# Two modulated convolution and recurrent mixing layers, then attention and product-key memory

A Trainium2 kernel in Tile, and a series of changes to it. Each change is traced through the code, then its result is given.

The activations sit in SBUF as `x`, 128 partitions by 8 chunks by 256 tokens, and `layer` runs twice before a third block. Each fp32 weight unit is loaded by the sync queue, split by `Stream` into a high and a low float32r tile, and used, mostly by `three`, as three matmuls that accumulate in PSUM. The banks come from three tags: two "mm" slots, two "aux" slots and four "acc" slots. Side work such as the `ada` generators, which fill eight columns of `mods[l]` per part, waits in `bgq` or `fillq`, and `bg` or `fill` advances it between matmul units; one `bg` call spends credit against the cost that each step yields. Tile derives the semaphores from the order in which the code reads and writes each tile, so a read is ordered only behind writes that stand before it in that order.

## The inputs

The reference program's inputs, by name, type and shape:

~~~text
x: float32 [1, 256, 1024]
c: float32 [1, 1024]
w_ada: float32 [2, 1024, 6144]
b_ada: float32 [2, 6144]
g_pre_mix: float32 [2, 1024]
g_post_mix: float32 [2, 1024]
g_pre_mlp: float32 [2, 1024]
g_post_mlp: float32 [2, 1024]
w_in: float32 [2, 1024, 4096]
w_conv_m: float32 [2, 4, 1024]
b_conv_m: float32 [2, 1024]
w_q: float32 [2, 4, 256, 256]
w_k: float32 [2, 4, 256, 256]
w_v: float32 [2, 4, 256, 256]
w_gates: float32 [2, 3072, 8]
b_gates: float32 [2, 8]
g_mh: float32 [2, 1024]
w_dw: float32 [2, 31, 1024]
b_dw: float32 [2, 1024]
g_cn: float32 [2, 1024]
b_cn: float32 [2, 1024]
w_out: float32 [2, 2048, 1024]
w_ff1: float32 [2, 1024, 4096]
w_ff2: float32 [2, 4096, 1024]
mem_2: float32 [1, 256, 1024]
rel_bias_2: float32 [32, 16]
g_mix_2: float32 [1, 1024]
w_in_2: float32 [1, 1024, 6704]
w_pool_grp_2: float32 [1, 4, 128, 128]
pool_scale_2: float32 [1, 512]
w_pool_out_2: float32 [1, 512, 1024]
w_cmp_k_2: float32 [1, 2048, 64]
w_cmp_v_2: float32 [1, 2048, 64]
pe_k_2: float32 [1, 32, 64]
pe_v_2: float32 [1, 32, 64]
w_nsa_out_2: float32 [1, 1024, 1024]
g_mem_2: float32 [1, 1024]
w_mem_kv_2: float32 [1, 1024, 1024]
w_x_out_2: float32 [1, 512, 1024]
w_o_2: float32 [1, 1024, 1024]
g_ffn_2: float32 [1, 1024]
w_peer_q_2: float32 [1, 1024, 2048]
peer_sub_keys_2: float32 [1, 8, 2, 128, 128]
peer_u_2: float32 [1, 16384, 1024]
peer_v_2: float32 [1, 16384, 1024]
g_final_2: float32 [1024]
~~~

## The kernel

This version passes the check below. Parts that the changes do not touch are left out, as marked.

~~~python
import math
from contextlib import ExitStack
import concourse.bass as bass
import concourse.tile as tile
from concourse import mybir
from concourse._compat import with_exitstack
F32 = mybir.dt.float32
F32R = mybir.dt.float32r
U32 = mybir.dt.uint32
AF = mybir.ActivationFunctionType
OP = mybir.AluOpType
PSUM = bass.MemoryType.PSUM
P = 128
T = 256
D = 1024
KC = 8
L1 = 2
N_B = 101
STORE = 72
EPS = 1e-6
COLS = {}
NCOL = 0
for _l in range(L1):
    for _n, _w in (("b_ada", 48), ("g_pre_mix", 8), ("g_post_mix", 8), ("g_pre_mlp", 8), ("g_post_mlp", 8),
                   ("b_conv_m", 8), ("g_mh", 8), ("b_dw", 8), ("g_cn", 8), ("b_cn", 8),
                   ("w_conv_m", 32), ("w_dw", 256), ("b_gi", 1), ("b_gf", 1)):
        COLS[_n, _l] = (NCOL, _w)
        NCOL += _w
# ... lines 29 to 31 left out
CONST = {}
NCONST = 0
# ... lines 34 to 36 left out
class Stream:
    RAW, HI, LO = 4, 4, 3
    def __init__(self, nc, pool):
        self.nc, self.pool = nc, pool
        self.units = []
        self.n_dma = self.n_hi = self.n_lo = self.n_use = 0
        self.raw, self.hi, self.lo = {}, {}, {}
        self.sub = nc.vector
    def add(self, ap):
        self.units.append(ap)
    def pump(self):
        nc, n = self.nc, len(self.units)
        while True:
            moved = False
            while self.n_dma < n and self.n_dma < self.n_lo + self.RAW:
                t = self.pool.tile([P, KC, P], F32, name="wraw", tag="wraw", bufs=self.RAW)
                nc.sync.dma_start(t, self.units[self.n_dma])
                self.raw[self.n_dma] = t
                self.n_dma += 1
                moved = True
            i = self.n_hi
            if i < self.n_dma and i < self.n_use + self.HI:
                self.hi[i] = self.pool.tile([P, KC, P], F32R, name="whi", tag="whi", bufs=self.HI)
                nc.scalar.copy(self.hi[i], self.raw[i])
                self.n_hi += 1
                moved = True
            i = self.n_lo
            if i < self.n_hi and i < self.n_use + self.LO:
                self.lo[i] = self.pool.tile([P, KC, P], F32R, name="wlo", tag="wlo", bufs=self.LO)
                self.sub.tensor_tensor(out=self.lo[i], in0=self.raw.pop(i), in1=self.hi[i].bitcast(F32),
                                       op=OP.subtract)
                self.n_lo += 1
                moved = True
            if not moved:
                break
    def next(self):
        self.pump()
        i = self.n_use
        assert i < self.n_lo
        self.n_use += 1
        return self.hi.pop(i), self.lo.pop(i)
@with_exitstack
def build(ctx: ExitStack, tc: tile.TileContext, A, out, stop=None):
    nc = tc.nc
    ctx.enter_context(tc.manual_schedule())
    ADA = 3.0
    const = ctx.enter_context(tc.tile_pool(name="const", bufs=1))
    wp = ctx.enter_context(tc.tile_pool(name="wp", bufs=1))
    act = ctx.enter_context(tc.tile_pool(name="act", bufs=11))
    sm = ctx.enter_context(tc.tile_pool(name="sm", bufs=2))
    ps = ctx.enter_context(tc.tile_pool(name="ps", bufs=1, space=PSUM))
    dram = ctx.enter_context(tc.tile_pool(name="dram", bufs=1, space=bass.MemoryType.DRAM))
    b1_stack = ExitStack()
    b1 = b1_stack.enter_context(tc.tile_pool(name="b1", bufs=1))
    def big(name, shape=(P, KC, T), dt=F32):
        return act.tile(list(shape), dt, name=name, tag="act")
    def small(name, n=T, bufs=2):
        return sm.tile([P, n], F32, name=name, tag=name, bufs=bufs)
    def mm_bank():
        return ps.tile([P, 512], F32, name="mm", tag="mm", bufs=2)
    def aux_bank():
        return ps.tile([P, 512], F32, name="aux", tag="aux", bufs=2)
    def acc_bank():
        return ps.tile([P, 512], F32, name="acc", tag="acc", bufs=4)
# ... lines 101 to 103 left out
    cols = const.tile([P, NCOL], F32, name="cols")
    nc.sync.dma_start(cols, A["cols"])
    def col(name, l=None, i=0, n=1):
        o, w = COLS[(name, l)] if l is not None else COLS[name]
        return cols[:, o + i:o + i + n]
    x = const.tile([P, KC, T], F32, name="x")
    nc.sync.dma_start(x, A["xT"])
    cst = const.tile([P, NCONST], F32, name="cst")
    nc.sync.dma_start(cst, A["cst"])
    def cc(name, i=0, n=None):
        o, w = CONST[name]
        return cst[:, o + i:o + i + (n or w)]
    ident = cc("ident")
    eps = const.tile([P, 1], F32, name="eps")
    nc.gpsimd.memset(eps, EPS)
    ones = {}
    for d in (1, 128, 256):
        ones[d] = const.tile([P, P], F32, name=f"ones{d}")
        nc.gpsimd.memset(ones[d], 1.0 / d)
    table = [None]
    def tab(name):
        if table[0] != name:
            sc.preload_act_table_set(name)
            table[0] = name
    LNEXP, SILU, EXP = "natural_log_exp_and_others", "silu_and_others", "exp_and_others"
    pending = []
    def flush():
        while pending:
            pending.pop(0)()
    def split_chunk(src, hi, lo):
        sc.copy(hi, src)
        pending.append(lambda: ve.tensor_tensor(out=lo, in0=src, in1=hi.bitcast(F32), op=OP.subtract))
    later = []
    def run_later():
        while later:
            later.pop(0)()
    bgq, fillq = [], []
    credit = [0.0]
    def bg(budget):
        credit[0] += budget
        while bgq and credit[0] > 0:
            try:
                credit[0] -= next(bgq[0]) or 1.0
            except StopIteration:
                bgq.pop(0)
        if not bgq:
            credit[0] = 0.0
    def fill(n):
        while n > 0 and fillq:
            try:
                next(fillq[0])
                n -= 1
            except StopIteration:
                fillq.pop(0)
    def finish(g):
        for _ in g:
            pass
    ws = Stream(nc, wp)
    def three(o, hi, lo, rhs, start, stop):
        xh, xl = rhs
        mm(o, hi, xh, start=start, stop=False)
        mm(o, hi, xl, start=False, stop=False)
        mm(o, lo, xh, start=False, stop=stop)
    def unit(rhs, o, start, stop):
        flush()
        hi, lo = ws.next()
        for k in range(KC):
            three(o, hi[:, k, :], lo[:, k, :], rhs[k], start and k == 0, stop and k == KC - 1)
            if k == 3:
                run_later()
    def unit_pair(rhs, outs):
        flush()
        w = [ws.next() for _ in outs]
        for k in range(KC):
            for o, (hi, lo) in zip(outs, w):
                three(o, hi[:, k, :], lo[:, k, :], rhs[k], k == 0, k == KC - 1)
            if k == 3:
                run_later()
    def pairs(hi, lo):
        return [(hi[:, k, :], lo[:, k, :]) for k in range(KC)]
    def sum_acc(o, sq, k):
        mm(o[:, :T], ones[1], sq, start=k == 0, stop=k == KC - 1)
    def rstd_of(o):
        r = small("rs_r")
        tab(LNEXP)
        sc.activation(r, o[:, :T], AF.Ln, bias=eps, scale=1.0 / D)
        sc.activation(r, r, AF.Exp, scale=-0.5)
        return r
    def sumsq(src):
        o = aux_bank()
        for k in range(KC):
            q = small("sq", bufs=2)
            sc.activation(q, src[:, k, :], AF.Square)
            sum_acc(o, q, k)
        return o
    def modulated(src, o, scale, shift, pump=False):
        r = rstd_of(o)
        hi, lo = big("h_h", dt=F32R), big("h_l", dt=F32R)
# ... lines 202 to 213 left out
    def premod(l, g, isc):
        s = b1.tile([P, KC], F32, name="premod", tag="premod", bufs=2)
        ve.scalar_tensor_tensor(out=s, in0=mods[l][:, isc * 8:isc * 8 + 8], scalar=1.0, in1=col(g, l, n=8),
                                op0=OP.add, op1=OP.mult)
        return s
    def gated(l, g, igt):
        s = b1.tile([P, KC], F32, name="gated", tag="gated", bufs=2)
        ve.tensor_tensor(out=s, in0=mods[l][:, igt * 8:igt * 8 + 8], in1=col(g, l, n=8), op=OP.mult)
        return s
    def evict_y(o, y, k, gcol, so):
        q = small("sq", bufs=2)
        sc.activation(q, o, AF.Square)
        sc.activation(y[:, k, :], o, AF.Identity, scale=gcol[:, k:k + 1])
        later.append(lambda: sum_acc(so, q, k))
    def residual(y, so):
        run_later()
        r = rstd_of(so)
        fill(2)
        o = aux_bank()
        for k in range(KC):
            t = small("ta", bufs=3)
            ve.tensor_tensor(out=t, in0=y[:, k, :], in1=r, op=OP.mult)
            ve.tensor_tensor(out=x[:, k, :], in0=x[:, k, :], in1=t, op=OP.add)
            q = small("sq", bufs=2)
            sc.activation(q, x[:, k, :], AF.Square)
            sum_acc(o, q, k)
            if k % 2:
                fill(1)
        return o
    tab(SILU)
    csil = const.tile([P, KC], F32, name="csil")
    sc.activation(csil, col("c", n=8), AF.Silu)
    crep = const.tile([P, KC, 32], F32, name="crep")
    ve.tensor_copy(crep, csil[:, :, None].to_broadcast([P, KC, 32]))
    mods = [const.tile([P, 48], F32, name=f"mod{l}") for l in range(L1)]
    def ada(l, part, bank, ahead, eng):
        wt = {}
        def load(n):
            if n < 4:
                wt[n] = big("wada", (P, 2, D))
                eng.dma_start(wt[n], A["w_ada"][l, 2 * n * P:2 * (n + 1) * P, part * D:(part + 1) * D].rearrange(
                    "(a p) d -> p a d", a=2))
        for n in range(ahead):
            load(n)
        yield ADA
        o = bank()
        for n in range(4):
            w = wt.pop(n)
            for a in range(2):
                for g in range(4):
                    mm(o[32 * g:32 * g + 32, 0:T], crep[:, 2 * n + a, :], w[:, a, g * T:(g + 1) * T],
                       start=n == 0 and a == 0, stop=n == 3 and a == 1, tile_position=(0, 32 * g))
            load(n + ahead)
            yield ADA
        row = b1.tile([P, 512], F32, name="wide", tag="wide", bufs=3)
        sc.copy(row[:, 0:T], o[:, 0:T])
        yield 1.0
        tr = bank()
        for b in range(2):
            nc.tensor.transpose(tr[:, b * P:(b + 1) * P], row[:, b * P:(b + 1) * P], ident)
        m = mods[l][:, part * 8:(part + 1) * 8]
        src = tr[:, 0:T].rearrange("p (b g r) -> p g b r", b=2, g=4)[:, :, :, 0]
        ve.tensor_tensor(out=m.rearrange("p (g b) -> p g b", b=2), in0=src,
                         in1=col("b_ada", l, part * 8, 8).rearrange("p (g b) -> p g b", b=2), op=OP.add)
        yield 1.0
    rvd = dram.tile([16, 384], F32, name="rvd")
    def bias_rows():
        relx = b1.tile([33, 16], F32, name="relx")
        nc.gpsimd.memset(relx[32:33, :], -1e30)
        nc.sync.dma_start(relx[0:32, :], A["rel"])
        oh = b1.tile([P, 512], F32, name="wide", tag="wide", bufs=3)[0:33, 0:384]
        nc.sync.dma_start(oh, A["buckets"])
        o = aux_bank()
        mm(o[0:16, 0:384], relx, oh, start=True, stop=True)
        rv = b1.tile([P, 512], F32, name="wide", tag="wide", bufs=3)[0:16, 0:384]
        ve.tensor_copy(rv, o[0:16, 0:384])
        nc.gpsimd.dma_start(rvd, rv)
    memo = {}
    def memory_prep():
        mt = big("mem")
        nc.gpsimd.dma_start(mt, A["memT"])
        yield
        o = aux_bank()
        for k in range(KC):
            q = small("sq", bufs=2)
# ... lines 299 to 306 left out
        for k in range(KC):
            t = small("tb", bufs=3)
            ve.scalar_tensor_tensor(out=t, in0=mt[:, k, :], scalar=col("g_mem_2", i=k), in1=r, op0=OP.mult, op1=OP.mult)
            flush()
            split_chunk(t, hi[:, k, :], lo[:, k, :])
            if k % 2:
                yield
# ... lines 314 to 316 left out
    def memory_keys():
        for c in range(4):
            o = mm_bank()
            hi, lo = ws.next()
            for k in range(KC):
                three(o[:, :T], hi[:, k, :], lo[:, k, :], memo["h"][k], k == 0, k == KC - 1)
                if k % 2:
                    yield
            sc.copy(memo["kv"][:, 0, c, :], o[:, :T])
    def memory_values():
        outs = [mm_bank(), mm_bank()]
        for _ in token_major(memo["h"], outs, 4, 512):
            yield
        for s in range(2):
            sc.copy(memo["kv"][:, 1, 2 * s:2 * s + 2, :].rearrange("p a b -> p (a b)"), outs[s])
    def token_major(rhs, outs, n_units, n):
        per = 1024 // n
        for u in range(n_units):
            hi, lo = ws.next()
            h2 = hi.rearrange("p a b -> p (a b)")
            l2 = lo.rearrange("p a b -> p (a b)")
# ... lines 338 to 362 left out
        for j in range(P):
            if j + STORE < P:
                ws.add(A["pu"][j + STORE])
            ws.add(A["pv"][:, j, :].rearrange("i (c d) -> i c d", c=KC))
    apad = [b1.tile([P, 288], F32, name=f"apad{i}") for i in range(2)]
    xpad = [b1.tile([P, 3 + T], F32, name=f"xpad{i}") for i in range(3)]
    for t in apad + xpad:
        nc.gpsimd.memset(t, 0.0)
    cvd = [dram.tile([D, 288], F32, name=f"cvd{l}") for l in range(L1)]
    def layer(l, xo):
        h = modulated(x, xo, premod(l, "g_pre_mix", 1), mods[l][:, 0:8], l == 0)
        tab(SILU)
        wg = b1.tile([P, 24, 32], F32, name="wg", tag="wg", bufs=1)
        nc.gpsimd.dma_start(wg, A["wg"][l])
        if l == 0:
            bgq.extend(ada(0, n, acc_bank, 2, nc.gpsimd) for n in (2, 3, 4))
        else:
            bgq.extend(ada(1, n, acc_bank, 2, nc.gpsimd) for n in (2, 3, 4, 5))
        win = {}
        def conv_load(c):
            if c >= KC:
                return
            r = b1.tile([P, 4, 284], F32, name="cwin", tag="cwin", bufs=2)
            src = cvd[l][:, :]
            for j in range(4):
                nc.sync.dma_start(r[32 * j:32 * j + 32],
                                    bass.AP(tensor=src.tensor, offset=src.offset + c * P * 288 + j,
                                            ap=[[288, 32], [32 * 288, 4], [1, 284]]))
            t = b1.tile([P, 32, 32], F32, name="ctap", tag="ctap", bufs=2)
            nc.gpsimd.tensor_tensor(out=t, in0=col("w_dw", l, c * 32, 32)[:, :, None].to_broadcast([P, 32, 32]),
                                    in1=cc("diag")[:, None, :].to_broadcast([P, 32, 32]), op=OP.mult)
            win[c] = (r, t)
        def conv31(c):
            o = aux_bank()
            r, t = win.pop(c)
            for k in range(8):
                for g in range(4):
                    mm(o[32 * g:32 * g + 32, 0:T], t[:, g * 8 + k, :], r[:, g, 4 * k:4 * k + T], start=k == 0,
                       stop=k == 7, tile_position=(0, 32 * g))
                if k % 2:
                    yield
            conv_load(c + 2)
            sc.activation(cv[:, c, :], o[:, 0:T], AF.Identity, bias=col("b_dw", l, c), scale=0.5)
        def conv_norm(c2):
            mu = aux_bank()
            cp2 = cv[:, 2 * c2:2 * c2 + 2, :].rearrange("p a b -> p (a b)")
            mm(mu, ones[128], cp2, start=True, stop=True)
            ve.tensor_tensor(out=cp2, in0=cp2, in1=mu, op=OP.subtract)
            sq = b1.tile([P, 512], F32, name="wide", tag="wide", bufs=3)
            sc.activation(sq, cp2, AF.Square)
            yield
            mm(mu, ones[128], sq, start=True, stop=True)
            s2 = b1.tile([P, 512], F32, name="wide", tag="wide", bufs=3)
            tab(LNEXP)
            sc.activation(s2, mu, AF.Ln, bias=eps)
            sc.activation(s2, s2, AF.Exp, scale=-0.5)
            ve.tensor_tensor(out=cp2, in0=cp2, in1=s2, op=OP.mult)
            yield
        for c in range(KC):
            ob, oa = mm_bank(), mm_bank()
            if c == 0:
                unit_pair(h, [ob[:, :T], oa[:, :T]])
            else:
                unit(h, ob[:, :T], True, True)
            sg = small("sg")
            sc.activation(sg, ob[:, :T], AF.Tanh, scale=0.5)
            bg(1)
            if c:
                unit(h, oa[:, :T], True, True)
            ap = apad[c % 2]
            ve.scalar_tensor_tensor(out=ap[:, 30:286], in0=sg, scalar=1.0, in1=oa[:, :T], op0=OP.add, op1=OP.mult)
            nc.gpsimd.dma_start(cvd[l][c * P:(c + 1) * P, :], ap)
            bg(1)
        conv_load(0)
        conv_load(1)
        xms = {}
        xmh, xml = big("xm_h", dt=F32R), big("xm_l", dt=F32R)
        xch, xcl = big("xc_h", dt=F32R), big("xc_l", dt=F32R)
        def conv4(c):
            t = small("ta", bufs=3)
            xm = xms.pop(c)
            sc.activation(t, xm[:, 0:T], AF.Identity, scale=col("w_conv_m", l, c * 4), bias=col("b_conv_m", l, c))
            for k in range(1, 4):
                ve.scalar_tensor_tensor(out=t, in0=xm[:, k:k + T], scalar=col("w_conv_m", l, c * 4 + k), in1=t,
                                        op0=OP.mult, op1=OP.add)
            xc = small("tb", bufs=3)
            sc.activation(xc, t, AF.Silu)
            split_chunk(xc, xch[:, c, :], xcl[:, c, :])
        sz = big("sz")
        hg = b1.tile([P, KC], F32, name="hg", tag="hg", bufs=2)
        ve.tensor_scalar(hg, col("g_mh", l, n=8), 0.5, None, op0=OP.mult)
        for c in range(KC):
            o = mm_bank()
            unit(h, o[:, :T], True, True)
            xm = xms[c] = xpad[c % 3]
            sc.copy(xm[:, 3:], o[:, :T])
            split_chunk(xm[:, 3:], xmh[:, c, :], xml[:, c, :])
            if c:
                conv4(c - 1)
            bg(1)
            o = mm_bank()
            unit(h, o[:, :T], True, True)
            sc.activation(sz[:, c, :], o[:, :T], AF.Tanh, scale=0.5)
            sc.activation(sz[:, c, :], sz[:, c, :], AF.Identity, scale=hg[:, c:c + 1], bias=hg[:, c:c + 1])
            bg(1)
        conv4(KC - 1)
        bg(1000)
        cv = big("cv")
        for c in range(KC):
            bgq.append(conv31(c))
            if c % 2:
                bgq.append(conv_norm(c // 2))
        flush()
        v = big("v", (P, 2, 4, 256))
        vsum = b1.tile([P, 2, 4], F32, name="vsum", tag="vsum", bufs=1)
        for hp in range(2):
            hi, lo = ws.next()
            for j in range(2):
                hd = 2 * hp + j
                for s in range(2):
                    o = mm_bank()
                    for k in range(2):
                        xh = xmh[:, hd * 2 + k, s * P:(s + 1) * P]
                        xl = xml[:, hd * 2 + k, s * P:(s + 1) * P]
                        wi = (j * 2 + k) * 2
                        wh = hi[:, wi:wi + 2, :].rearrange("p a b -> p (a b)")
                        wl = lo[:, wi:wi + 2, :].rearrange("p a b -> p (a b)")
                        mm(o[:, :T], xh, wh, start=k == 0, stop=False)
# ... lines 491 to 494 left out
        def transpose_v(c2):
            o = aux_bank()
            for j in range(2):
                c = 2 * c2 + j
                for s in range(2):
                    nc.tensor.transpose(o[:, j * T + s * P:j * T + (s + 1) * P],
                                        v[:, s, c // 2, (c % 2) * P:(c % 2 + 1) * P], ident)
            ve.tensor_copy(vT[:, 2 * c2:2 * c2 + 2, :].rearrange("p a b -> p (a b)"), o)
        q, kk = big("q"), big("k")
        n = 0
        for dst in (q, kk):
            for hp in range(2):
                hi, lo = ws.next()
                for j in range(2):
                    hd = 2 * hp + j
                    for m in range(2):
                        o = mm_bank()
                        for k in range(2):
                            wi = (j * 2 + k) * 2 + m
                            three(o[:, :T], hi[:, wi, :], lo[:, wi, :],
                                  (xch[:, hd * 2 + k, :], xcl[:, hd * 2 + k, :]), k == 0, k == 1)
                        sc.copy(dst[:, hd * 2 + m, :], o[:, :T])
                transpose_v(n)
                n += 1
        go = aux_bank()
        for i in (4, 5, 2, 3, 0, 1):
            for g in range(4):
# ... lines 522 to 528 left out
        bg(1)
        gp = aux_bank()
        mm(gp[:, 0:T], cc("sel_f"), gsb, start=True, stop=True)
        mm(gp[:, T:], cc("sel_i"), gsb, start=True, stop=True)
        fg, ig, ft = rows[:, 1, :], rows[:, 2, :], rows[:, 3, :]
        bcum, rr, mx, emt = rows[:, 4, :], rows[:, 5, :], rows[:, 6, :], rows[:, 7, :]
        tab(LNEXP)
        sc.activation(ft, gp[:, 0:T], AF.Abs, bias=col("b_gf", l))
        sc.activation(ft, ft, AF.Exp, scale=-1.0)
        sc.activation(ft, ft, AF.Ln, bias=1.0)
        ve.tensor_scalar(fg, gp[:, 0:T], col("b_gf", l), 0.0, op0=OP.add, op1=OP.min)
        ve.tensor_scalar(ig, gp[:, T:], col("b_gi", l), None, op0=OP.add)
        ss = []
        def scores(hd):
            so = acc_bank()
            ss.append(so)
            for k in range(2):
                kc = hd * 2 + k
                mm(so[:, 0:T], kk[:, kc, 0:P], q[:, kc, :], start=k == 0, stop=k == 1)
            for k in range(2):
                kc = hd * 2 + k
                mm(so[:, T:384], kk[:, kc, P:], q[:, kc, P:], start=k == 0, stop=k == 1)
# ... lines 551 to 556 left out
        bg(2)
        rT = aux_bank()
        for s in range(2):
            nc.tensor.transpose(rT[:, s * P:(s + 1) * P], rr[:, s * P:(s + 1) * P], ident)
        ve.tensor_tensor_scan(mx, one_row, rr, 0.0, op0=OP.mult, op1=OP.max)
        negm = b1.tile([P, 512], F32, name="wide", tag="wide", bufs=3)[:, 0:384]
        ve.tensor_scalar(negm[:, 0:T], mx, -1.0, None, op0=OP.mult)
        ve.tensor_scalar(negm[:, T:], mx[:, P:], -1.0, None, op0=OP.mult)
        rc = b1.tile([P, 2, 4], F32, name="rc", tag="rc", bufs=1)
        ve.tensor_copy(rc, rT[:, 0:T].rearrange("p (s h r) -> p s h r", s=2, h=4)[:, :, :, 0])
        ve.tensor_tensor(out=emt, in0=bcum, in1=mx, op=OP.add)
        nv = b1.tile([P, 2, 4], F32, name="nv", tag="nv", bufs=1)
# ... lines 569 to 571 left out
        def weights(hd):
            wb = mm_bank()
            mm(wb[:, 0:384], cc("sel_b", hd * P, P), negm, start=True, stop=True)
            w = b1.tile([P, 384], F32, name="mw", tag="mw", bufs=2)
            tab(LNEXP)
            sc.activation(w[:, 0:T], wb[:, 0:T], AF.Exp, bias=rc[:, 0, hd:hd + 1])
            sc.activation(w[:, T:], wb[:, T:384], AF.Exp, bias=rc[:, 1, hd:hd + 1])
            for o in (0, T):
                nc.gpsimd.affine_select(w[:, o:o + P], w[:, o:o + P], pattern=[[1, P]], compare_op=OP.is_ge,
                                        fill=0.0, base=0, channel_multiplier=-1)
            wts.append(w)
        weights(0)
        sc.activation(emt, emt, AF.Exp, scale=-1.0)
        den = aux_bank()
        nsb = big("nsb")
        for hd in range(4):
            for s in range(2):
                ve.tensor_scalar(v[:, s, hd, :], v[:, s, hd, :], nv[:, s, hd:hd + 1], None, op0=OP.add)
            sw = b1.tile([P, 384], F32, name="msw", tag="msw", bufs=2)
# ... lines 591 to 594 left out
            bg(1)
            no = acc_bank()
            for e in range(2):
                mm(no[:, e * T:(e + 1) * T], v[:, 0, hd, e * P:(e + 1) * P], sw[:, 0:T], start=True, stop=False)
# ... lines 599 to 603 left out
            sq = b1.tile([P, 512], F32, name="wide", tag="wide", bufs=3)
# ... lines 605 to 617 left out
        sc.activation(vv, vv, AF.Ln)
        sc.activation(vv, vv, AF.Exp, scale=-0.5)
        bg(4)
        hmh, hml = big("hm_h", dt=F32R), big("hm_l", dt=F32R)
        for hd in range(4):
            o = acc_bank()
            mm(o[:, 0:T], cc("sel_b", hd * P, P), vv, start=True, stop=True)
            for e in range(2):
                c = hd * 2 + e
                ve.tensor_tensor(out=nsb[:, c, :], in0=nsb[:, c, :], in1=o[:, 0:T], op=OP.mult)
                flush()
                split_chunk(nsb[:, c, :], hmh[:, c, :], hml[:, c, :])
            bg(1)
        bg(10000)
        ah, al = big("a_h", dt=F32R), big("a_l", dt=F32R)
        hm = pairs(hmh, hml)
        accs = [acc_bank() for _ in range(4)]
        yo = [accs[m // 2][:, (m % 2) * T:(m % 2 + 1) * T] for m in range(KC)]
        tab(SILU)
        if l == 1 and stop is None:
            bgq.append(memory_prep())
        for m in range(KC):
            unit(hm, yo[m], m % 2 == 0, False)
            sc.activation(cv[:, m, :], cv[:, m, :], AF.Silu, bias=col("b_cn", l, m), scale=col("g_cn", l, m))
            split_chunk(cv[:, m, :], ah[:, m, :], al[:, m, :])
            bg(1)
        if l == 0:
            fillq.append(ada(0, 5, mm_bank, 4, nc.gpsimd))
            fill(1)
        elif stop is None:
            fillq.append(memory_keys())
        gc = gated(l, "g_post_mix", 2)
        y = big("y")
        so = aux_bank()
        for m in range(KC):
            unit(pairs(ah, al), yo[m], False, m % 2 == 1)
            bg(1)
            if m % 2:
                evict_y(yo[m - 1], y, m - 1, gc, so)
                evict_y(yo[m], y, m, gc, so)
        bg(1000)
        xo = residual(y, so)
        h = modulated(x, xo, premod(l, "g_pre_mlp", 4), mods[l][:, 24:32])
        fill(1000)
        accs = [acc_bank() for _ in range(4)]
        yo = [accs[m // 2][:, (m % 2) * T:(m % 2 + 1) * T] for m in range(KC)]
        gc = gated(l, "g_post_mlp", 5)
        so = None
        if l == 0 and stop is None:
            bgq.append(ada(1, 0, aux_bank, 2, nc.gpsimd))
        def square(c, o, fh, fl):
            r = small("ta", bufs=3)
            sc.activation(r, o, AF.Relu)
            f = small("tb", bufs=3)
            sc.activation(f, r, AF.Square)
            split_chunk(f, fh[:, c, :], fl[:, c, :])
        for kg in range(4):
            fh, fl = big("f_h", dt=F32R), big("f_l", dt=F32R)
            for c in range(KC):
                if kg == 0 and c < 2:
                    if c == 0:
                        o2 = [mm_bank()[:, :T] for _ in range(2)]
                        unit_pair(h, o2)
                    square(c, o2[c], fh, fl)
                    continue
                o = mm_bank()
                unit(h, o[:, :T], True, True)
                square(c, o[:, :T], fh, fl)
                bg(1)
            if kg == 3:
                y = big("y")
                so = aux_bank()
                if l == 0:
                    fillq.append(ada(1, 1, mm_bank, 4, nc.gpsimd))
                    fill(1)
                elif stop is None:
                    fillq.append(memory_values())
            for m in range(KC):
                unit(pairs(fh, fl), yo[m], kg == 0 and m % 2 == 0, kg == 3 and m % 2 == 1)
                if kg == 3 and m % 2:
                    evict_y(yo[m - 1], y, m - 1, gc, so)
                    evict_y(yo[m], y, m, gc, so)
        return residual(y, so)
    bias_rows()
    if stop is None or stop < 2:
        parts = [ada(0, n, mm_bank, 4, nc.sync) for n in (1, 0)]
        for g in parts:
            next(g)
        xo = sumsq(x)
        for g in parts:
            finish(g)
        for l in range(L1):
            xo = layer(l, xo)
            fill(1000)
            if stop == l:
                break
    else:
        xo = sumsq(x)
    b1_stack.close()
    if stop is not None and stop < 2:
        nc.sync.dma_start(out, x)
        return
    if stop is not None:
        finish(memory_prep())
        flush()
        finish(memory_keys())
        finish(memory_values())
    wk_stack = ctx.enter_context(ExitStack())
    wk = wk_stack.enter_context(tc.tile_pool(name="wk", bufs=1))
    wcmp = big("wcmp", (P, 2, 16, 64))
    nc.sync.dma_start(wcmp, A["wcmp"])
    pe = wk.tile([P, 2, 16], F32, name="pe")
    nc.sync.dma_start(pe, A["pe"])
    wgrp = wk.tile([P, 4, P], F32, name="wgrp")
    nc.sync.dma_start(wgrp, A["wgrp"])
    src = rvd[:, :]
    tzs = []
    for g2 in range(2):
        tz = big("tz", (P, KC, T))
        nc.sync.dma_start(tz, bass.AP(tensor=src.tensor, offset=src.offset + g2 * 8 * 384,
                                      ap=[[1, P], [384, 8], [1, T]]))
        tzs.append(tz)
    kcz = wk.tile([P, 4, 32], F32, name="kcz")
    nc.gpsimd.memset(kcz, 0.0)
    vcx = wk.tile([P, 2, 4, 32], F32, name="vcx")
    nc.gpsimd.memset(vcx, 0.0)
    vcr = wk.tile([P, 4, 4, 64], F32, name="vcr")
    nc.gpsimd.memset(vcr, 0.0)
    tcm = wk.tile([P, 2, 16, 32], F32, name="tcm")
    nc.gpsimd.memset(tcm, -1e30)
    up = wk.tile([P, 16 + T], F32, name="up")
    nc.gpsimd.memset(up[:, 0:16], 0.0)
    mkv = memo["kv"]
    h = modulated(x, xo, col("g_mix_2", n=8), None)
    tab(EXP)
    kz = big("kz", (P, 4, 512))
    nc.gpsimd.memset(kz, 0.0)
    def tokens(i, outs):
        tok = wk.tile([P, 4, T], F32, name="tok", tag="st", bufs=2)
        for c in range(2):
            for hf in range(2):
                r = slice(64 * hf, 64 * hf + 64)
                sc.copy(tok[0:64, 2 * c + hf, :], outs[c][r, :T])
                ve.tensor_copy(tok[64:128, 2 * c + hf, 0:T - 1], outs[c][r, 1:T])
        blk = wk.tile([P, 16, 4, 15], F32, name="blk", tag="pt", bufs=2)
# ... lines 763 to 767 left out
    def compress(i, blk):
        o = aux_bank()
        for l in range(16):
            for hf in range(2):
# ... lines 772 to 780 left out
    def spread_vc():
        tr = aux_bank()
        for gp in range(2):
            nc.tensor.transpose(tr[:, gp * P:(gp + 1) * P], vcx[:, gp].rearrange("p a b -> p (a b)"), ident)
        for r in range(4):
            b = slice(32 * r, 32 * r + 32)
            ve.tensor_copy(vcr[b, r].rearrange("p a b -> p (a b)"), tr[b, 0:T])
    outs = [mm_bank(), mm_bank()]
    unit_pair(h, [o[:, :T] for o in outs])
    blk_k = tokens(0, outs)
    outs = [mm_bank(), mm_bank()]
    for o in outs:
        unit(h, o[:, :T], True, True)
    compress(0, blk_k)
    blk_v = tokens(1, outs)
    bgs = wk.tile([P, 2, 3, 16], F32, name="bgs")
    o = mm_bank()
    unit(h, o[:, :T], True, True)
    bgT = small("ta", bufs=3)
    sc.activation(bgT, o[:, :T], AF.Tanh, scale=0.5)
    def spread_gates():
        tr = aux_bank()
        for t in range(2):
            nc.tensor.transpose(tr[:, t * P:(t + 1) * P], bgT[:, t * P:(t + 1) * P], ident)
        ve.tensor_scalar(bgs.rearrange("p t b h -> p t (b h)"),
                         tr[:, 0:T].rearrange("p (t n) -> p t n", t=2)[:, :, 0:48], 1.0, 0.5, op0=OP.add,
                         op1=OP.mult)
        ve.tensor_scalar(bgs[:, 0, 0, :], bgs[:, 0, 0, :], cc("has"), None, op0=OP.mult)
# ... lines 809 to 811 left out
    for c in range(KC):
        o = mm_bank()
        unit(h, o[:, :T], True, True)
        sc.activation(q[:, c, :], o[:, :T], AF.Copy, scale=0.125)
        if c == 0:
            later.append(spread_vc)
# ... lines 818 to 822 left out
    pct = wk.tile([P, 4, T], F32, name="pct")
    def cmp_steps(g):
        gp = g // 2
        o = aux_bank()
        for r in range(4):
            mm(o[32 * r:32 * r + 32, 0:T], kcz[:, g, :], q[:, gp * 4 + r, :], start=True, stop=True,
# ... lines 829 to 835 left out
        p = wk.tile([P, 2, 4, 32], F32, name="pc", tag="pc", bufs=2)
# ... lines 837 to 839 left out
        m = wk.tile([P, 2, 4], F32, name="cm", tag="cm", bufs=2)
# ... lines 841 to 855 left out
    def cmp_all():
        gens = [cmp_steps(g) for g in range(4)]
        for n in range(7):
            for g in range(3, -1, -1):
                if 0 <= n - g < 4:
                    next(gens[g])
            yield
# ... lines 863 to 878 left out
    def cross():
# ... lines 880 to 883 left out
        def c1(t, h2):
            if h2 == 0:
                ps_[t] = (wk.tile([P, 4, T], F32, name="xp", tag="st", bufs=2),
                          wk.tile([P, 4], F32, name="xm4", tag="xm4", bufs=2),
                          wk.tile([P, 4], F32, name="xf4", tag="xf4", bufs=2))
# ... lines 889 to 900 left out
        def c2(t):
            p, m, f = ps_[t]
            ve.reciprocal(f, f)
            for hd in range(4):
                ve.tensor_scalar(p[:, hd, :], p[:, hd, :], f[:, hd:hd + 1], None, op0=OP.mult)
# ... lines 906 to 914 left out
        def c4(hd):
            o = aux_bank()
            for mb in range(2):
                vv = mkv[:, 1].rearrange("p a b -> p (a b)")[:, mb * 512 + hd * P:mb * 512 + (hd + 1) * P]
                mm(o[:, 0:T], vv, pt[:, hd, mb, :], start=mb == 0, stop=mb == 1)
            split_chunk(o[:, 0:T], xo2[0][:, 0, hd, :], xo2[0][:, 1, hd, :])
# ... lines 921 to 941 left out
    vt = wk.tile([P, 2, 2, T], F32, name="vt")
# ... lines 943 to 950 left out
    def att_scores(u):
# ... lines 952 to 954 left out
        st = wk.tile([P, 2, 2, ns], F32, name="st", tag="st", bufs=2)
# ... lines 956 to 964 left out
        m = wk.tile([P, 2, 2], F32, name="sm4", tag="sm4", bufs=3)
        m4 = m.rearrange("p i b -> p (i b)")
        ve.tensor_reduce(m4, s4, axis=mybir.AxisListType.X, op=OP.max, negate=True)
        f = wk.tile([P, 2, 2], F32, name="sf4", tag="sf4", bufs=3)
# ... lines 969 to 972 left out
    def att_scale(u, st, f):
        g, tch, rp = u
        s4 = st.rearrange("p i b s -> p (i b) s")
        f4 = f.rearrange("p i b -> p (i b)")
        ve.reciprocal(f4, f4)
        hd = g * 4 + rp * 2
        ve.tensor_tensor(out=f, in0=f, in1=bgs[:, tch, 1:3, hd:hd + 2].rearrange("p b h -> p h b"), op=OP.mult)
        for n in range(4):
            ve.tensor_scalar(s4[:, n, :], s4[:, n, :], f4[:, n:n + 1], None, op0=OP.mult)
    def att_transpose(u, st):
        g, tch, rp = u
        nb = 2 if tch else 1
        pt = wk.tile([P, 2 * nb, 2, P], F32, name="pt", tag="pt", bufs=2)
# ... lines 986 to 1029 left out
    def pool_mix(g, pl):
        o = mm_bank()
        mm(o[:, :T], wgrp[:, g, :], pl, start=True, stop=True)
        t = small("tb", bufs=3)
        sc.activation(t, o[:, :T], AF.Copy, scale=col("pool_scale_2", i=g))
        split_chunk(t, plh[:, g, :], pll[:, g, :])
# ... lines 1036 to 1074 left out
    def y_half(rh, rl, key):
        def f(o, c):
            if c % 2 == 0:
                half[key] = ws.next()
            hi, lo = half[key]
            for k in range(4):
                n = (c % 2) * 4 + k
                three(o, hi[:, n, :], lo[:, n, :], (rh[:, k, :], rl[:, k, :]), k == 0, k == 3)
        return f
# ... lines 1084 to 1096 left out
    def project(c, o):
        ve.scalar_tensor_tensor(out=x[:, c, :], in0=o[:, :T], scalar=0.5, in1=x[:, c, :], op0=OP.mult, op1=OP.add)
        sq = small("sq", bufs=2)
        sc.activation(sq, x[:, c, :], AF.Square)
        later.append(lambda: sum_acc(xo, sq, c))
# ... lines 1102 to 1116 left out
    pp = ctx.enter_context(tc.tile_pool(name="pp", bufs=1))
# ... lines 1118 to 1120 left out
    iota = pp.tile([P, P], F32, name="iota")
    nc.gpsimd.iota(iota, pattern=[[1, P]], base=0, channel_multiplier=0, allow_small_or_imprecise_dtypes=True)
    sv = pp.tile([P, 2, 16, 16], F32, name="sv")
    iu = pp.tile([P, 2, 16, 16], U32, name="iu")
    icol, jcol, gcol = [pp.tile([P, T], F32, name=n) for n in ("icol", "jcol", "gcol")]
    def top16(src, val, idx):
        w = pp.tile([P, T], F32, name="tk", tag="tk", bufs=2)[:, 0:src.shape[-1]]
        ve.max(val[:, 0:8], src)
        ve.max_index(idx[:, 0:8], val[:, 0:8], src)
        ve.match_replace(w, val[:, 0:8], src, -3e38)
        ve.max(val[:, 8:16], w)
        ve.max_index(idx[:, 8:16], val[:, 8:16], w)
    def keys(grp, t, bank):
        for i in range(4):
            hp = grp * 4 + i
            top16(bank[:, i * P:(i + 1) * P], sv[:, t, hp, :], iu[:, t, hp, :])
            yield 1.7
    def route(t):
        X = mybir.AxisListType.X
        fi = pp.tile([P, 16, 16], F32, name="fi", tag="fi", bufs=1)
        ve.tensor_copy(fi, iu[:, t])
        cand = pp.tile([P, 8, 16, 16], F32, name="cand", tag="st8", bufs=2)
# ... lines 1143 to 1146 left out
        best = pp.tile([P, 8, 16], F32, name="best", tag="best", bufs=1)
        pos = pp.tile([P, 2, 8, 16], U32, name="pos", tag="pos", bufs=1)
# ... lines 1149 to 1154 left out
        pf = pp.tile([P, 2, 8, 16], F32, name="pf", tag="pf", bufs=1)
        ve.tensor_copy(pf, pos)
        top = pp.tile([P, 8], F32, name="top", tag="top", bufs=1)
# ... lines 1158 to 1160 left out
        sm8 = pp.tile([P, 8], F32, name="sm8", tag="sm8", bufs=1)
# ... lines 1162 to 1166 left out
        for s in range(2):
            eq = pp.tile([P, 8, 16, 16], F32, name="eq", tag="st8", bufs=2)
# ... lines 1169 to 1184 left out
    NB = 4
    KBUD, UBUD, WCOST = 2.6, 2.6, 1.2
    wd = dram.tile([16, P, P * 16], F32, name="wd")
    def onehots(b):
        oa = pp.tile([P, NB, P], F32, name="oa", tag="oa", bufs=2)
        ob = pp.tile([P, NB, P], F32, name="ob", tag="ob", bufs=2)
        for i in range(NB):
            t = b * NB + i
            ve.tensor_scalar(oa[:, i, :], iota, icol[:, t:t + 1], None, op0=OP.is_equal)
            ve.tensor_scalar(ob[:, i, :], iota, jcol[:, t:t + 1], gcol[:, t:t + 1], op0=OP.is_equal, op1=OP.mult)
        return oa, ob
    wts = {}
    def load_w(jb):
        w = pp.tile([P, 16, 8, 16], F32, name="wt", tag="st8", bufs=2)
        nc.sync.dma_start(w.rearrange("p g j t -> p g (j t)"),
                          wd[:, :, jb * 128:(jb + 1) * 128].rearrange("g p n -> p g n"))
        wts[jb] = w
    def weights():
        nxt = onehots(0)
        stg = None
        for b in range(T // NB):
# ... lines 1206 to 1211 left out
            if b % 4 == 0:
                stg = pp.tile([P, P, 16], F32, name="stg", tag="st8", bufs=2)
# ... lines 1214 to 1230 left out
            def score(i=i, hp=hp, qc=qc, banks=banks):
                for t in range(2):
                    mm(banks[t][:, i * P:(i + 1) * P], qc[:, t * P:(t + 1) * P], sk[:, hp, :], start=True, stop=True)
            later.append(score)
            bg(KBUD)
        def select(grp=grp, banks=banks):
            for t in range(2):
                g = keys(grp, t, banks[t])
                gens.append(g)
                bgq.append(g)
# ... lines 1241 to 1243 left out
    def slot(j):
        j %= STORE
        return store[j // 8][:, j % 8, :]
    def u_unit(j):
        o = mm_bank()
        unit(h, o[:, :T], True, True)
        return o
# ... lines 1251 to 1256 left out
    def weighted(j):
        if j % 8 == 0 and j // 8 + 1 < 16:
            load_w(j // 8 + 1)
        w = wts[j // 8][:, :, j % 8, :]
        g = small("ta", bufs=3)
        ve.tensor_tensor(out=g.rearrange("p (a b) -> p a b", a=16), in0=slot(j).rearrange("p (a b) -> p a b", a=16),
                         in1=w, op=OP.mult)
        return g
    def split(g):
        gh = pp.tile([P, T], F32R, name="gh", tag="gh", bufs=2)
        gl = pp.tile([P, T], F32R, name="gl", tag="gl", bufs=2)
        split_chunk(g, gh, gl)
        flush()
        return gh, gl
# ... lines 1271 to 1298 left out
def layout(inp):
    import numpy as np
    f = {k: np.asarray(v) for k, v in inp.items()}
    def colmat(v, w):
        return v.reshape(w, P).T
    def actT(v):
        return v.reshape(T, KC, P).transpose(2, 1, 0)
    cols = np.zeros((P, NCOL), np.float32)
    def put(name, l, a):
        o, w = COLS[(name, l)] if l is not None else COLS[name]
        cols[:, o:o + w] = a
# ... lines 1310 to 1325 left out
    def putc(name, a):
        o, w = CONST[name]
        cst[:, o:o + w] = a
# ... lines 1329 to 1335 left out
    def tiles(w):
        K, M = w.shape
        return w.reshape(K // P, P, M // P, P).transpose(2, 1, 0, 3)
# ... lines 1339 to 1364 left out
    def kvc(i):
        return w2[:, o_kv + 256 * i:o_kv + 256 * (i + 1)]
    def rows(w, n):
        return w.reshape(w.shape[0] * n // 1024 // P, 1024 // n, P, n).transpose(0, 2, 1, 3).reshape(-1, P, KC, P)
    def halves(w):
        t = tiles(w)
        return t.reshape(4, 2, P, 4, P).transpose(0, 2, 1, 3, 4).reshape(4, P, KC, P)
# ... lines 1372 to 1407 left out
def kernel(**inputs):
# ... lines 1409 to 1413 left out
    aps = {n: nc.dram_tensor(n, a.shape, mybir.dt.from_np(a.dtype), kind="ExternalInput").ap()
           for n, a in arrays.items()}
    out = nc.dram_tensor("out", (P, KC, T), F32, kind="ExternalOutput").ap()
# ... lines 1417 to 1421 left out
~~~

## The check

Each version is built for the chip and then run in the instruction-level simulator with its race detector on. The run must end, and the outputs must be finite and agree with the reference within bounds. A version can fail by a data race (a PSUM bank conflict among them), a semaphore race, a deadlock, NaN or inf, wrong values, a read of memory that it has not written, or a refusal by the build. The simulator fills memory that was never written with NaN and refuses most reads of bytes that still belong to an earlier tile. Tile gives a tile its slot at its first write; tiles of one tag take their slots in the order in which the code first writes them, while other ready work may be reordered; a deadlock over slots is found when the kernel is built.

## Change 1, to the kernel above

~~~diff
--- before.py
+++ after.py
@@ -79,7 +79,7 @@
 def build(ctx: ExitStack, tc: tile.TileContext, A, out, stop=None):
     nc = tc.nc
     ctx.enter_context(tc.manual_schedule())
-    ADA = 3.0
+    ADA = 2.8
     const = ctx.enter_context(tc.tile_pool(name="const", bufs=1))
     wp = ctx.enter_context(tc.tile_pool(name="wp", bufs=1))
     act = ctx.enter_context(tc.tile_pool(name="act", bufs=11))
@@ -375,9 +375,9 @@
         wg = b1.tile([P, 24, 32], F32, name="wg", tag="wg", bufs=1)
         nc.gpsimd.dma_start(wg, A["wg"][l])
         if l == 0:
-            bgq.extend(ada(0, n, acc_bank, 2, nc.gpsimd) for n in (2, 3, 4))
+            bgq.extend(ada(0, n, acc_bank, 2, nc.gpsimd) for n in (2, 3))
         else:
-            bgq.extend(ada(1, n, acc_bank, 2, nc.gpsimd) for n in (2, 3, 4, 5))
+            bgq.append(ada(1, 4, acc_bank, 2, nc.gpsimd))
         win = {}
         def conv_load(c):
             if c >= KC:
@@ -438,13 +438,15 @@
         xms = {}
         xmh, xml = big("xm_h", dt=F32R), big("xm_l", dt=F32R)
         xch, xcl = big("xc_h", dt=F32R), big("xc_l", dt=F32R)
-        def conv4(c):
+        def taps(c):
             t = small("ta", bufs=3)
             xm = xms.pop(c)
             sc.activation(t, xm[:, 0:T], AF.Identity, scale=col("w_conv_m", l, c * 4), bias=col("b_conv_m", l, c))
             for k in range(1, 4):
                 ve.scalar_tensor_tensor(out=t, in0=xm[:, k:k + T], scalar=col("w_conv_m", l, c * 4 + k), in1=t,
                                         op0=OP.mult, op1=OP.add)
+            return t
+        def conv4(c, t):
             xc = small("tb", bufs=3)
             sc.activation(xc, t, AF.Silu)
             split_chunk(xc, xch[:, c, :], xcl[:, c, :])
@@ -457,21 +459,23 @@
             xm = xms[c] = xpad[c % 3]
             sc.copy(xm[:, 3:], o[:, :T])
             split_chunk(xm[:, 3:], xmh[:, c, :], xml[:, c, :])
+            bg(1)
             if c:
-                conv4(c - 1)
-            bg(1)
+                conv4(c - 1, t)
             o = mm_bank()
             unit(h, o[:, :T], True, True)
             sc.activation(sz[:, c, :], o[:, :T], AF.Tanh, scale=0.5)
             sc.activation(sz[:, c, :], sz[:, c, :], AF.Identity, scale=hg[:, c:c + 1], bias=hg[:, c:c + 1])
+            t = taps(c)
             bg(1)
-        conv4(KC - 1)
-        bg(1000)
+        conv4(KC - 1, t)
         cv = big("cv")
         for c in range(KC):
             bgq.append(conv31(c))
             if c % 2:
                 bgq.append(conv_norm(c // 2))
+        if l == 0:
+            bgq.append(ada(0, 4, acc_bank, 2, nc.gpsimd))
         flush()
         v = big("v", (P, 2, 4, 256))
         vsum = b1.tile([P, 2, 4], F32, name="vsum", tag="vsum", bufs=1)
@@ -664,7 +668,9 @@
         gc = gated(l, "g_post_mlp", 5)
         so = None
         if l == 0 and stop is None:
-            bgq.append(ada(1, 0, aux_bank, 2, nc.gpsimd))
+            bgq.extend(ada(1, n, aux_bank, 2, nc.gpsimd) for n in (0, 2, 3))
+        elif l == 1:
+            bgq.append(ada(1, 5, aux_bank, 2, nc.gpsimd))
         def square(c, o, fh, fl):
             r = small("ta", bufs=3)
             sc.activation(r, o, AF.Relu)
~~~

The change spreads the `ada` modulation parts differently over the two layers, moving part 5 of layer 1 into its MLP, and splits `taps` out of `conv4`. Two things are to be checked: whether `gated(l, "g_post_mlp", 5)` reads `mods[1]` only after `ada(1, 5)` has written it, and whether `ada` generators on `aux_bank` leave the two "aux" slots free for `so` and `residual`.

Part 5 of `mods[1]` is columns 40 to 47, and `ada(1, 5, aux_bank, 2, nc.gpsimd)` writes them in its last step. In layer 1 the code runs `fill(1000)`, then `gc = gated(l, "g_post_mlp", 5)`, and only afterwards reaches `elif l == 1:`, where that generator enters `bgq`. Its first step comes with the `bg(1)` of chunk 2. `gated` is a plain call whose `ve.tensor_tensor` takes `mods[l][:, igt * 8:igt * 8 + 8]` as `in0`, so the read precedes the write and Tile has no earlier write to place it behind. Layer 0 escapes: its `ada(0, 5, ...)` sits in `fillq`, and the `fill` calls end it before the same line.

One `ada` costs 5 x 2.8 + 2 = 16 units, and the MLP makes 6 + 24 = 30 `bg(1)` calls. In layer 0, `ada(1, 0)` has ended at `so = aux_bank()` and `ada(1, 2)` holds at most one bank. `so` takes another, and `residual` writes its own bank after `rstd_of(so)`. The banks suffice; layer 1 reads unwritten columns 40 to 47.

Verdict: it reads memory that it has not written, or goes out of bounds.

Result: the version read memory that it had not written, or went out of bounds.

~~~text
RuntimeError: Attempt to read data for sbuf tensor mod1_97 (id: 16) accessed memory that's uninitialized
~~~

## Change 2, to the kernel above

~~~diff
--- before.py
+++ after.py
@@ -448,24 +448,27 @@
             xc = small("tb", bufs=3)
             sc.activation(xc, t, AF.Silu)
             split_chunk(xc, xch[:, c, :], xcl[:, c, :])
+        for c in range(KC):
+            o = mm_bank()
+            unit(h, o[:, :T], True, True)
+            xm = xms[c] = b1.tile([P, 3 + T], F32, name="xm", tag="xm", bufs=3)
+            nc.gpsimd.memset(xm[:, 0:3], 0.0)
+            sc.copy(xm[:, 3:], o[:, :T])
+            split_chunk(xm[:, 3:], xmh[:, c, :], xml[:, c, :])
+            if c:
+                conv4(c - 1)
+            bg(1)
         sz = big("sz")
         hg = b1.tile([P, KC], F32, name="hg", tag="hg", bufs=2)
         ve.tensor_scalar(hg, col("g_mh", l, n=8), 0.5, None, op0=OP.mult)
         for c in range(KC):
             o = mm_bank()
             unit(h, o[:, :T], True, True)
-            xm = xms[c] = xpad[c % 3]
-            sc.copy(xm[:, 3:], o[:, :T])
-            split_chunk(xm[:, 3:], xmh[:, c, :], xml[:, c, :])
-            if c:
-                conv4(c - 1)
-            bg(1)
-            o = mm_bank()
-            unit(h, o[:, :T], True, True)
+            if c == 0:
+                conv4(KC - 1)
             sc.activation(sz[:, c, :], o[:, :T], AF.Tanh, scale=0.5)
             sc.activation(sz[:, c, :], sz[:, c, :], AF.Identity, scale=hg[:, c:c + 1], bias=hg[:, c:c + 1])
             bg(1)
-        conv4(KC - 1)
         bg(1000)
         cv = big("cv")
         for c in range(KC):
~~~

The change computes all eight `xm` chunks before all eight `sz` chunks, and takes `xm` from a rotating tag instead of `xpad`. Two things are to be checked: whether the order in which `ws.next()` hands out weight units matches the new order of `unit` calls, and whether each `xm` tile has its three leading zeros and keeps its slot until `conv4` has read it.

`Stream.next` returns units in the order of `ws.add`, by `i = self.n_use`. The kernel before the diff draws sixteen units here in alternation: counted from 0 in this block, unit 2c makes `xm` chunk c and unit 2c + 1 makes `sz` chunk c. The diff changes neither an `ws.add` line nor the weight arrays.

The new first loop draws units 0 to 7, so `xm` chunk c gets unit c; the second draws 8 to 15, so `sz` chunk c gets unit 8 + c. Only `xm` chunk 0 and `sz` chunk 7 meet their own weights. `xm` chunk 1 is multiplied by the weights of `sz` chunk 0, and `sz` chunk 0 by those of `xm` chunk 4. Every unit is `[P, KC, P]`, so no shape refuses the mix.

Each `xm` tile has columns 0 to 2 cleared and 3 to 258 copied, all 259. `conv4(c - 1)` reads it one trip later, and `conv4(KC - 1)` reads chunk 7 in the next loop, so two of three slots are live. The tiles are sound; their finite contents are wrong.

Verdict: it gives wrong values.

Result: the version gave wrong values.

~~~text
output 0 (1, 256, 1024): relative error 7.843e-01 (under 2e-2 is asked for); farthest at (0, 144, 199): -1.6904741525650024 for 3.0141098499298096
~~~

## Change 3, to the kernel above

~~~diff
--- before.py
+++ after.py
@@ -683,7 +683,6 @@
                 o = mm_bank()
                 unit(h, o[:, :T], True, True)
                 square(c, o[:, :T], fh, fl)
-                bg(1)
             if kg == 3:
                 y = big("y")
                 so = aux_bank()
@@ -700,12 +699,8 @@
         return residual(y, so)
     bias_rows()
     if stop is None or stop < 2:
-        parts = [ada(0, n, mm_bank, 4, nc.sync) for n in (1, 0)]
-        for g in parts:
-            next(g)
+        finish(ada(0, 0, mm_bank, 8, nc.sync))
         xo = sumsq(x)
-        for g in parts:
-            finish(g)
         for l in range(L1):
             xo = layer(l, xo)
             fill(1000)
~~~

The change removes `bg(1)` from the MLP's chunk loop and reduces the start-up modulation to one `ada` call for part 0 of layer 0. Two things are to be checked: whether part 1 of `mods[0]` is written before `premod(l, "g_pre_mix", 1)` reads it, and whether `ada(1, 0)` has run to its end before layer 1 reads `mods[1][:, 0:8]`.

`premod(l, "g_pre_mix", 1)` reads `mods[0][:, 8:16]` as the first work of layer 0. Before it the start-up now runs `finish(ada(0, 0, mm_bank, 8, nc.sync))`, which writes columns 0 to 7, and `sumsq(x)`, which writes none of `mods`. The list over `(1, 0)` was where part 1 of layer 0 was produced. The other `ada` calls for layer 0 carry parts 2, 3 and 4 in `bgq` and part 5 in `fillq`, all queued after this read. Columns 8 to 15 of `mods[0]` are therefore unwritten when the `ve.scalar_tensor_tensor` in `premod` takes them as `in0`.

`ada(1, 0, aux_bank, 2, nc.gpsimd)` enters `bgq` before the MLP loop of layer 0. With `bg(1)` gone, the rest of that loop and `residual` advance only `fillq`, through `fill`. The generator has not taken its first step when layer 1 hands `mods[1][:, 0:8]` to `modulated`. That is a second fault, a whole layer later; the read of `mods[0]` in the opening statement of layer 0 is met first.

Verdict: it reads memory that it has not written, or goes out of bounds.

Result: the version read memory that it had not written, or went out of bounds.

~~~text
RuntimeError: Attempt to read data for sbuf tensor mod0_96 (id: 15) accessed memory that's uninitialized
~~~

## Change 4, to the kernel above

~~~diff
--- before.py
+++ after.py
@@ -79,7 +79,7 @@
 def build(ctx: ExitStack, tc: tile.TileContext, A, out, stop=None):
     nc = tc.nc
     ctx.enter_context(tc.manual_schedule())
-    ADA = 3.0
+    ADA = 2.8
     const = ctx.enter_context(tc.tile_pool(name="const", bufs=1))
     wp = ctx.enter_context(tc.tile_pool(name="wp", bufs=1))
     act = ctx.enter_context(tc.tile_pool(name="act", bufs=11))
@@ -375,9 +375,9 @@
         wg = b1.tile([P, 24, 32], F32, name="wg", tag="wg", bufs=1)
         nc.gpsimd.dma_start(wg, A["wg"][l])
         if l == 0:
-            bgq.extend(ada(0, n, acc_bank, 2, nc.gpsimd) for n in (2, 3, 4))
+            bgq.extend(ada(0, n, acc_bank, 2, nc.gpsimd) for n in (2, 3))
         else:
-            bgq.extend(ada(1, n, acc_bank, 2, nc.gpsimd) for n in (2, 3, 4, 5))
+            bgq.append(ada(1, 4, acc_bank, 2, nc.gpsimd))
         win = {}
         def conv_load(c):
             if c >= KC:
@@ -438,13 +438,15 @@
         xms = {}
         xmh, xml = big("xm_h", dt=F32R), big("xm_l", dt=F32R)
         xch, xcl = big("xc_h", dt=F32R), big("xc_l", dt=F32R)
-        def conv4(c):
+        def taps(c):
             t = small("ta", bufs=3)
             xm = xms.pop(c)
             sc.activation(t, xm[:, 0:T], AF.Identity, scale=col("w_conv_m", l, c * 4), bias=col("b_conv_m", l, c))
             for k in range(1, 4):
                 ve.scalar_tensor_tensor(out=t, in0=xm[:, k:k + T], scalar=col("w_conv_m", l, c * 4 + k), in1=t,
                                         op0=OP.mult, op1=OP.add)
+            return t
+        def conv4(c, t):
             xc = small("tb", bufs=3)
             sc.activation(xc, t, AF.Silu)
             split_chunk(xc, xch[:, c, :], xcl[:, c, :])
@@ -457,21 +459,23 @@
             xm = xms[c] = xpad[c % 3]
             sc.copy(xm[:, 3:], o[:, :T])
             split_chunk(xm[:, 3:], xmh[:, c, :], xml[:, c, :])
+            bg(1)
             if c:
-                conv4(c - 1)
-            bg(1)
+                conv4(c - 1, t)
             o = mm_bank()
             unit(h, o[:, :T], True, True)
             sc.activation(sz[:, c, :], o[:, :T], AF.Tanh, scale=0.5)
             sc.activation(sz[:, c, :], sz[:, c, :], AF.Identity, scale=hg[:, c:c + 1], bias=hg[:, c:c + 1])
+            t = taps(c)
             bg(1)
-        conv4(KC - 1)
-        bg(1000)
+        conv4(KC - 1, t)
         cv = big("cv")
         for c in range(KC):
             bgq.append(conv31(c))
             if c % 2:
                 bgq.append(conv_norm(c // 2))
+        if l == 0:
+            bgq.append(ada(0, 4, acc_bank, 2, nc.gpsimd))
         flush()
         v = big("v", (P, 2, 4, 256))
         vsum = b1.tile([P, 2, 4], F32, name="vsum", tag="vsum", bufs=1)
@@ -661,10 +665,11 @@
         fill(1000)
         accs = [acc_bank() for _ in range(4)]
         yo = [accs[m // 2][:, (m % 2) * T:(m % 2 + 1) * T] for m in range(KC)]
-        gc = gated(l, "g_post_mlp", 5)
         so = None
         if l == 0 and stop is None:
-            bgq.append(ada(1, 0, aux_bank, 2, nc.gpsimd))
+            bgq.extend(ada(1, n, aux_bank, 2, nc.gpsimd) for n in (0, 2, 3))
+        elif l == 1:
+            bgq.append(ada(1, 5, aux_bank, 2, nc.gpsimd))
         def square(c, o, fh, fl):
             r = small("ta", bufs=3)
             sc.activation(r, o, AF.Relu)
~~~

The change redistributes the `ada` parts over both layers, splits `taps` out of `conv4`, and deletes the `gated(l, "g_post_mlp", 5)` assignment. Two things are to be checked: whether the `gc` that the MLP's `evict_y` calls use holds the post-MLP gate, and whether the `ada` generators on `aux_bank` release their "aux" slots in time for `so` and `residual`.

`gc` is one local name of `layer`. The line `gc = gated(l, "g_post_mix", 2)` sets it before the mixing output is evicted, to part 2 of `mods[l]` times `g_post_mix`. The deleted line was the next assignment, part 5 times `g_post_mlp`. The MLP still calls `evict_y(yo[m], y, m, gc, so)` at `kg == 3`, and Python finds the old binding, so nothing stops the build. The tile is written and its "gated" slot is still its own, so the read is legal. `evict_y` scales every MLP chunk by `gcol[:, k:k + 1]`, and both layers add MLP outputs with the post-mix gate into `x`. Part 5 is computed and never applied.

One `ada` costs 5 x 2.8 + 2 = 16, against 30 `bg(1)` calls in the MLP. In layer 1, `ada(1, 5)` ends before `so = aux_bank()`. In layer 0, `ada(1, 2)` holds at most one bank, `so` takes the other, and `residual` writes its bank after `rstd_of(so)` has read `so`. The slots suffice, and the wrong gate gives finite, wrong values.

Verdict: it gives wrong values.

Result: the version gave wrong values.

~~~text
output 0 (1, 256, 1024): relative error 9.807e-01 (under 2e-2 is asked for); farthest at (0, 101, 450): -3.754087209701538 for 1.4796350002288818
~~~

## Change 5, to the kernel above

This one passes the check and is taken as given; a later change starts from it.

~~~diff
--- before.py
+++ after.py
@@ -79,7 +79,7 @@
 def build(ctx: ExitStack, tc: tile.TileContext, A, out, stop=None):
     nc = tc.nc
     ctx.enter_context(tc.manual_schedule())
-    ADA = 3.0
+    ADA = 2.8
     const = ctx.enter_context(tc.tile_pool(name="const", bufs=1))
     wp = ctx.enter_context(tc.tile_pool(name="wp", bufs=1))
     act = ctx.enter_context(tc.tile_pool(name="act", bufs=11))
@@ -375,9 +375,9 @@
         wg = b1.tile([P, 24, 32], F32, name="wg", tag="wg", bufs=1)
         nc.gpsimd.dma_start(wg, A["wg"][l])
         if l == 0:
-            bgq.extend(ada(0, n, acc_bank, 2, nc.gpsimd) for n in (2, 3, 4))
+            bgq.extend(ada(0, n, acc_bank, 2, nc.gpsimd) for n in (2, 3))
         else:
-            bgq.extend(ada(1, n, acc_bank, 2, nc.gpsimd) for n in (2, 3, 4, 5))
+            bgq.append(ada(1, 4, acc_bank, 2, nc.gpsimd))
         win = {}
         def conv_load(c):
             if c >= KC:
@@ -438,13 +438,15 @@
         xms = {}
         xmh, xml = big("xm_h", dt=F32R), big("xm_l", dt=F32R)
         xch, xcl = big("xc_h", dt=F32R), big("xc_l", dt=F32R)
-        def conv4(c):
+        def taps(c):
             t = small("ta", bufs=3)
             xm = xms.pop(c)
             sc.activation(t, xm[:, 0:T], AF.Identity, scale=col("w_conv_m", l, c * 4), bias=col("b_conv_m", l, c))
             for k in range(1, 4):
                 ve.scalar_tensor_tensor(out=t, in0=xm[:, k:k + T], scalar=col("w_conv_m", l, c * 4 + k), in1=t,
                                         op0=OP.mult, op1=OP.add)
+            return t
+        def conv4(c, t):
             xc = small("tb", bufs=3)
             sc.activation(xc, t, AF.Silu)
             split_chunk(xc, xch[:, c, :], xcl[:, c, :])
@@ -457,21 +459,23 @@
             xm = xms[c] = xpad[c % 3]
             sc.copy(xm[:, 3:], o[:, :T])
             split_chunk(xm[:, 3:], xmh[:, c, :], xml[:, c, :])
+            bg(1)
             if c:
-                conv4(c - 1)
-            bg(1)
+                conv4(c - 1, t)
             o = mm_bank()
             unit(h, o[:, :T], True, True)
             sc.activation(sz[:, c, :], o[:, :T], AF.Tanh, scale=0.5)
             sc.activation(sz[:, c, :], sz[:, c, :], AF.Identity, scale=hg[:, c:c + 1], bias=hg[:, c:c + 1])
+            t = taps(c)
             bg(1)
-        conv4(KC - 1)
-        bg(1000)
+        conv4(KC - 1, t)
         cv = big("cv")
         for c in range(KC):
             bgq.append(conv31(c))
             if c % 2:
                 bgq.append(conv_norm(c // 2))
+        if l == 0:
+            bgq.append(ada(0, 4, acc_bank, 2, nc.gpsimd))
         flush()
         v = big("v", (P, 2, 4, 256))
         vsum = b1.tile([P, 2, 4], F32, name="vsum", tag="vsum", bufs=1)
@@ -661,10 +665,11 @@
         fill(1000)
         accs = [acc_bank() for _ in range(4)]
         yo = [accs[m // 2][:, (m % 2) * T:(m % 2 + 1) * T] for m in range(KC)]
-        gc = gated(l, "g_post_mlp", 5)
         so = None
         if l == 0 and stop is None:
-            bgq.append(ada(1, 0, aux_bank, 2, nc.gpsimd))
+            bgq.extend(ada(1, n, aux_bank, 2, nc.gpsimd) for n in (0, 2, 3))
+        elif l == 1:
+            bgq.append(ada(1, 5, aux_bank, 2, nc.gpsimd))
         def square(c, o, fh, fl):
             r = small("ta", bufs=3)
             sc.activation(r, o, AF.Relu)
@@ -685,6 +690,8 @@
                 square(c, o[:, :T], fh, fl)
                 bg(1)
             if kg == 3:
+                bg(1000)
+                gc = gated(l, "g_post_mlp", 5)
                 y = big("y")
                 so = aux_bank()
                 if l == 0:
~~~

## Change 6, to the kernel above

~~~diff
--- before.py
+++ after.py
@@ -429,7 +429,9 @@
             bg(1)
             if c:
                 unit(h, oa[:, :T], True, True)
-            ap = apad[c % 2]
+            ap = b1.tile([P, 288], F32, name="apad", tag="apad", bufs=2)
+            nc.gpsimd.memset(ap[:, 0:30], 0.0)
+            nc.gpsimd.memset(ap[:, 286:288], 0.0)
             ve.scalar_tensor_tensor(out=ap[:, 30:286], in0=sg, scalar=1.0, in1=oa[:, :T], op0=OP.add, op1=OP.mult)
             nc.gpsimd.dma_start(cvd[l][c * P:(c + 1) * P, :], ap)
             bg(1)
@@ -441,7 +443,8 @@
         def conv4(c):
             t = small("ta", bufs=3)
             xm = xms.pop(c)
-            sc.activation(t, xm[:, 0:T], AF.Identity, scale=col("w_conv_m", l, c * 4), bias=col("b_conv_m", l, c))
+            ve.tensor_scalar(t, xm[:, 0:T], col("w_conv_m", l, c * 4), col("b_conv_m", l, c), op0=OP.mult,
+                             op1=OP.add)
             for k in range(1, 4):
                 ve.scalar_tensor_tensor(out=t, in0=xm[:, k:k + T], scalar=col("w_conv_m", l, c * 4 + k), in1=t,
                                         op0=OP.mult, op1=OP.add)
~~~

The change replaces the two fixed `apad` buffers with a rotating tile whose edges are cleared each time, and moves the first tap of `conv4` to `ve.tensor_scalar`. Two things are to be checked: whether all 288 columns of each `ap` are written before the DMA to `cvd[l]` reads them, and whether `tensor_scalar` with its two column scalars yields the same scaled and biased `t`.

Each `ap` has 288 columns. The two memsets write 0 to 29 and 286 to 287, and `ve.scalar_tensor_tensor` writes 30 to 285: 30 + 2 + 256 = 288. All three stand before `nc.gpsimd.dma_start(cvd[l][c * P:(c + 1) * P, :], ap)`, so Tile makes the DMA wait for them. The tag has two slots, and the tile of trip c gets its slot at its first memset, after the DMA of trip c - 2 has released it. That DMA was issued earlier and waits on nothing from trip c, so no circle arises.

The old first tap was an `AF.Identity` activation, which the Trainium skill's page "ScalarE: Activation LUTs" gives as scale times input plus bias. The new call multiplies by `col("w_conv_m", l, c * 4)` and then adds `col("b_conv_m", l, c)`, the same expression up to fp32 rounding. Both scalars are F32 columns of `cols`, as the one shared scalar dtype of the page "VectorE: DVE Perf Modes" demands. The next tap reads `t` on the same engine, and Tile orders that read behind this write.

Verdict: it passes the check.

Result: the version passed the check.

## Change 7, on top of change 5

~~~diff
--- before.py
+++ after.py
@@ -665,6 +665,7 @@
         fill(1000)
         accs = [acc_bank() for _ in range(4)]
         yo = [accs[m // 2][:, (m % 2) * T:(m % 2 + 1) * T] for m in range(KC)]
+        gc = gated(l, "g_post_mlp", 5)
         so = None
         if l == 0 and stop is None:
             bgq.extend(ada(1, n, aux_bank, 2, nc.gpsimd) for n in (0, 2, 3))
~~~

The change adds a `gated(l, "g_post_mlp", 5)` call before the MLP loop and keeps the later one at `kg == 3`. Two things are to be checked: whether part 5 of `mods[l]` has been written in both layers when the added call reads it, and whether the two "gated" slots serve the extra tile while `evict_y` still uses the right `gc`.

In layer 0, `ada(0, 5, mm_bank, 4, nc.gpsimd)` sits in `fillq`, and the `fill` calls end it before `accs`, `yo` and the added call, so columns 40 to 47 of `mods[0]` are written. In layer 1 those columns of `mods[1]` belong to `ada(1, 5, aux_bank, 2, nc.gpsimd)`. That generator is put into `bgq` under `elif l == 1:`, below the added line, and takes its first step in the MLP's chunk loop. The `ve.tensor_tensor` of the added `gated` reads columns 40 to 47 at a point where no write to them exists, and the later write can only wait behind it.

A layer now makes three "gated" tiles on two slots. The post-mix tile has its last reader in `evict_y` before the MLP, so its slot is free for the tile made at `kg == 3`, and `gc` is rebound there before the MLP's first `evict_y`. The added tile is thus never used, and a chip would give the same output; the simulator refuses the read of unwritten bytes.

Verdict: it reads memory that it has not written, or goes out of bounds.

Result: the version read memory that it had not written, or went out of bounds.

~~~text
RuntimeError: Attempt to read data for sbuf tensor mod1_97 (id: 16) accessed memory that's uninitialized
~~~
